# A change to a kernel

A Trainium2 kernel in Tile.

## The inputs

From the reference program:

~~~python
D_MODEL = 2048
BATCH = 1
SEQ = 256
DEPTH = 1
EPS = 1e-6
NEG = -1e30
Q_BLOCK = 128
MLA_HEADS = 8
MLA_Q_LORA = 512
MLA_KV_LORA = 256
MLA_NOPE = 128
MLA_ROPE = 64
MLA_V = 128
ROPE_THETA = 10000.0
NSA_HEADS = 16
NSA_GROUPS = 2
NSA_HPG = NSA_HEADS // NSA_GROUPS
NSA_DK = 64
CMP_LEN = 32
CMP_STRIDE = 16
CMP_HIDDEN = 128
SLC_LEN = 64
SLC_TOPK = 16
WINDOW = 512
FORCE_SCORE = 1e4
MIX_WIDTH = MLA_HEADS * MLA_V + NSA_HEADS * NSA_DK
IN_SIZES = (MLA_Q_LORA, MLA_KV_LORA, MLA_ROPE, NSA_HEADS * NSA_DK) + (NSA_GROUPS * NSA_DK,) * 6 + (3 * NSA_HEADS,)
IN_COLS = sum(IN_SIZES)
D_FF = -(-8 * D_MODEL // (3 * 256)) * 256
kernel_name = 'hybrid_mla_nsa_parallel_heads'
_drawn_inputs = setup_inputs
def setup_inputs(seed: int = 0) -> dict:
    key = jax.random.key(seed)
    ks = jax.random.split(key, 24)
    f32 = jnp.float32
    def nrm(k, shape, fan_in):
        return jax.random.normal(k, shape, f32) * (fan_in ** -0.5)
    def gain(k, shape):
        return 1.0 + 0.01 * jax.random.normal(k, shape, f32)
    L = DEPTH
    return {
        'x': jax.random.normal(ks[0], (BATCH, SEQ, D_MODEL), f32),
        'attn_norm_g': gain(ks[1], (L, D_MODEL)),
        'w_in': nrm(ks[2], (L, D_MODEL, IN_COLS), D_MODEL),
        'mla_q_norm_g': gain(ks[3], (L, MLA_Q_LORA)),
        'mla_kv_norm_g': gain(ks[4], (L, MLA_KV_LORA)),
        'w_uq': nrm(ks[5], (L, MLA_Q_LORA, MLA_HEADS * (MLA_NOPE + MLA_ROPE)), MLA_Q_LORA),
        'w_uk': nrm(ks[6], (L, MLA_KV_LORA, MLA_HEADS * MLA_NOPE), MLA_KV_LORA),
        'w_uv': nrm(ks[7], (L, MLA_KV_LORA, MLA_HEADS * MLA_V), MLA_KV_LORA),
        'cmp_pos_k': 0.1 * jax.random.normal(ks[8], (L, CMP_LEN, NSA_DK), f32),
        'cmp_pos_v': 0.1 * jax.random.normal(ks[9], (L, CMP_LEN, NSA_DK), f32),
        'w_cmp_k1': nrm(ks[10], (L, CMP_LEN * NSA_DK, CMP_HIDDEN), CMP_LEN * NSA_DK),
        'w_cmp_k2': nrm(ks[11], (L, CMP_HIDDEN, NSA_DK), CMP_HIDDEN),
        'w_cmp_v1': nrm(ks[12], (L, CMP_LEN * NSA_DK, CMP_HIDDEN), CMP_LEN * NSA_DK),
        'w_cmp_v2': nrm(ks[13], (L, CMP_HIDDEN, NSA_DK), CMP_HIDDEN),
        'w_o': nrm(ks[14], (L, MIX_WIDTH, D_MODEL), MIX_WIDTH),
        'ffn_norm_g': gain(ks[15], (L, D_MODEL)),
        'w_gate': nrm(ks[16], (L, D_MODEL, D_FF), D_MODEL),
        'w_up': nrm(ks[17], (L, D_MODEL, D_FF), D_MODEL),
        'w_down': nrm(ks[18], (L, D_FF, D_MODEL), D_FF),
        'final_norm_g': gain(ks[19], (D_MODEL,)),
    }
def setup_inputs(seed=0):
    import zlib
    import numpy as np
    out = dict(_drawn_inputs(seed))
    spreads = {}
    factors = {'attn_norm_g': 8.0,
     'mla_q_norm_g': 8.0,
     'mla_kv_norm_g': 8.0,
     'cmp_pos_k': 8.0,
     'ffn_norm_g': 30.265,
     'final_norm_g': 33.868,
     'cmp_pos_v': 8.0}
    for name, (base, spread) in spreads.items():
        noise = np.random.default_rng([zlib.crc32(name.encode()), seed]).standard_normal(out[name].shape)
        drawn = base * np.exp(spread * noise) if base else spread * noise
        out[name] = jnp.asarray(drawn.astype(out[name].dtype))
    for name, factor in factors.items():
        out[name] = (out[name] * factor).astype(out[name].dtype)
    return out
~~~

## The kernel

This version passes the check below.

~~~python
from contextlib import ExitStack
import numpy as np
import concourse.bass as bass
import concourse.tile as tile
from concourse import mybir
from concourse._compat import with_exitstack
F32 = mybir.dt.float32
F32R = mybir.dt.float32r
BF16 = mybir.dt.bfloat16
AF = mybir.ActivationFunctionType
ALU = mybir.AluOpType
AX = mybir.AxisListType
P = 128
S = 256
D = 2048
KD = D // P
FF = 5632
NF = FF // P
NFH = NF // 2
EPS = 1e-6
NEG = -1e30
C_Q, C_KV, C_KR, C_NQ = 0, 512, 768, 832
C_KC, C_VC, C_KS, C_VS, C_KW, C_VW, C_G = 1856, 1984, 2112, 2240, 2368, 2496, 2624
G1W = 880
KSW = 544
MLA_SCALE = 192.0 ** -0.5
NSA_SCALE = 0.125
def program():
    s = [("w", ("g1", k)) for k in range(KD)]
    def w(*keys):
        return [("w", k) for k in keys]
    def A(name, i):
        return [(name, i, 0), (name, i, 1)]
    s += [("rb0",)] + w(("q", 0, 0)) + [("gates",)] + w(("q", 0, 1), ("w1k", 0), ("q", 1, 0))
    s += [("rope_k",)] + w(("w1k", 1), ("q", 1, 1), ("w1v", 0), ("cq", 0, 0))
    s += [("ck",)] + w(("w1v", 1), ("cq", 0, 1))
    extra = [A("cq", 1), A("cq", 2), A("cq", 3), A("ckv", 0), A("ckv", 1), [("uk", 0)],
             [("uk", 1), ("uv", 0), ("uv", 1)], [("uq", 0), ("uq", 1), ("uq", 2)],
             [("woN", 0, 0), ("uq", 3), ("woN", 0, 1)]]
    after = {(0, 3): [("cv",)], (3, 0): [("ssq", "q")], (3, 2): [("rb", "q")],
             (5, 0): [("ssq", "kv")], (5, 1): [("rb", "kv")], (8, 0): [("rope", 0), ("rope", 1)]}
    for p in range(9):
        d = (A("q", p + 2) if p + 2 < 8 else []) + extra[p]
        if p < 8:
            s += [("qk", p, 0)]
        if p > 1:
            s += [("pvc", p - 2)]
        for i, k in enumerate(d):
            s += w(k) + after.get((p, i), [])
            if i == 0 and p > 0:
                s += [("t", p - 1, 0)]
            if i == 1:
                if p < 8:
                    s += [("qk", p, 1)]
                if p > 0:
                    s += [("pv", p - 1, 0), ("t", p - 1, 1), ("tc", p - 1)]
            if i == 2 and p > 0:
                s += [("pv", p - 1, 1)]
    s += [("mqk", 0), ("pvc", 7)]
    extra = [[("woN", 0, 2), ("woN", 0, 3)]]
    for dg in range(1, 4):
        extra += [([("uq", 3 + dg)] if dg < 3 else []) + [("woN", dg, 0), ("woN", dg, 1)],
                  [("woN", dg, 2), ("woN", dg, 3)]]
    for m in range(1, 8):
        d = extra[m - 1]
        s += [("mqk", m)] + w(d[0]) + [("mt", m - 1)] + w(*d[1:]) + [("mpv", m - 1)]
    s += [("mt", 7)] + w(("woM", 0, 0)) + [("mpv", 7)] + w(("woM", 0, 1), ("woM", 0, 2), ("woM", 0, 3))
    for dg in range(1, 4):
        s += w(("woM", dg, 0), ("woM", dg, 1)) + [("tp", dg - 1)] + w(("woM", dg, 2), ("woM", dg, 3))
    for h in range(2):
        for f in range(h * NFH, (h + 1) * NFH):
            if f == 0:
                s += w(("gate", 0, 0), ("up", 0, 0)) + [("tp", 3)] + w(("gate", 1, 0), ("up", 1, 0))
                s += [("rb2",)] + w(("gate", 0, 1), ("up", 0, 1), ("gate", 1, 1), ("up", 1, 1))
            elif f > 1:
                s += w(*A("gate", f), *A("up", f))
        s += [("w", ("down", h, dg, j)) for dg in range(4) for j in range(NFH // 2)]
    return s
def plan():
    return [k[1] for k in program() if k[0] == "w"]
def width(key):
    return G1W if key[0] == "g1" else 1024
class Stream:
    DMA_AHEAD = 3
    SPLIT_AHEAD = 2
    def __init__(self, nc, pool, order, src):
        self.nc, self.pool, self.order, self.src = nc, pool, order, src
        self.raw, self.done = {}, {}
        self.nd = self.ns = self.nu = 0
        self.cuts = {0: (0, 368, G1W)}
        self.apart = {}
    def _dma(self, upto):
        while self.nd < min(upto, len(self.order)):
            i = self.nd
            w = width(self.order[i])
            t = self.pool.tile([P, 1024], F32, tag="wraw", name=f"wraw{i}", bufs=self.DMA_AHEAD)
            cut = self.cuts.get(i, (0, w))
            for c0, c1 in zip(cut, cut[1:]):
                self.nc.sync.dma_start(t[:, c0:c1], self.src(i)[:, c0:c1])
            self.raw[i] = t
            self.nd += 1
    def _split(self, upto):
        nc = self.nc
        while self.ns < min(upto, len(self.order)):
            i = self.ns
            self._dma(i + 1)
            raw = self.raw.pop(i)
            if self.order[i][0] in ("w1k", "w1v"):
                self.done[i] = raw
            else:
                w = width(self.order[i])
                if i in self.apart:
                    hi, lo = (self.apart[i].tile([P, 1024], F32R, name=f"w{n}{i}") for n in ("hi", "lo"))
                else:
                    hi, lo = (self.pool.tile([P, 1024], F32R, tag=f"w{n}", name=f"w{n}{i}", bufs=3)
                              for n in ("hi", "lo"))
                cut = self.cuts.get(i, (0, w))
                for c0, c1 in zip(cut, cut[1:]):
                    nc.scalar.copy(hi[:, c0:c1], raw[:, c0:c1])
                    nc.vector.tensor_sub(lo[:, c0:c1], raw[:, c0:c1], hi[:, c0:c1].bitcast(F32))
                self.done[i] = (hi, lo)
            self.ns += 1
    def get(self, key):
        i = self.nu
        assert self.order[i] == key, (self.order[i], key)
        self.nu += 1
        self._dma(i + self.DMA_AHEAD)
        self._split(i + self.SPLIT_AHEAD)
        return self.done.pop(i)
@with_exitstack
def layer_kernel(ctx: ExitStack, tc: tile.TileContext, a: dict, out: bass.AP):
    nc = tc.nc
    order = plan()
    i_w = [i for i, k in enumerate(order) if k[0] != "g1"][0]
    def wsrc(i):
        return a["g1"][i] if i < i_w else a["w"][i - i_w]
    cp = ctx.enter_context(tc.tile_pool(name="consts", bufs=1))
    wp = ctx.enter_context(tc.tile_pool(name="weights", bufs=1))
    W = Stream(nc, wp, order, wsrc)
    gcols = cp.tile([P, 38], F32, name="gcols")
    identb = cp.tile([P, P], BF16, name="identb")
    maskb = cp.tile([P, 2, P], BF16, name="maskb")
    cst1 = cp.tile([P, 544], F32, name="cst1")
    ident, maskf, w2 = cst1[:, 0:128], cst1[:, 128:256], cst1[:, 256:384]
    VM = cst1[:, 384:448].rearrange("p (t h c) -> p t h c", t=2, h=2)
    VV = cst1[:, 448:512].rearrange("p (t h c) -> p t h c", t=2, h=2)
    posk, posv = cst1[:, 512:528], cst1[:, 528:544]
    cst2 = cp.tile([P, 640], F32, name="cst2")
    perm, cosT, sinT = cst2[:, 0:128], cst2[:, 128:384], cst2[:, 384:640]
    dummy = cp.tile([P, 2], F32, name="dummy")
    half = cp.tile([P, 2], F32, name="half")
    ones = cp.tile([P, 1], F32, name="ones")
    x = cp.tile([P, 2, D], F32, name="x")
    RB = cp.tile([P, S], F32, name="RB")
    RBq = cp.tile([P, S], F32, name="RBq")
    RBkv = cp.tile([P, S], F32, name="RBkv")
    rstd = cp.tile([P, 4, 2], F32, name="rstd")
    ssq = cp.tile([P, 2, 2, 4], F32, name="ssq")
    gates = cp.tile([P, 2, 48], F32, name="gates")
    oT = cp.tile([P, 16, 2, S], F32R, name="oT")
    nc.gpsimd.memset(half, -0.5)
    nc.gpsimd.memset(ones, 1.0)
    nc.sync.dma_start(gcols, a["gcols"])
    nc.scalar.activation(dummy, half, AF.Exp)
    def rms_rstd(dst, ss, n):
        nc.vector.tensor_scalar(dst, ss, 1.0 / n, EPS, op0=ALU.mult, op1=ALU.add)
        nc.gpsimd.tensor_tensor(dst, dst, half, op=ALU.pow)
    def bcast_rows(dst, col, ps):
        for t in range(2):
            nc.tensor.transpose(ps[:, t * P:(t + 1) * P], col[:, t:t + 1].to_broadcast([P, P]), ident)
        nc.scalar.copy(dst, ps[:, 0:S])
    def mmA(ps, hi, lo, act, start, stop):
        nc.tensor.matmul(ps[0:hi.shape[1], :], hi, act, start=start, stop=False)
        nc.tensor.matmul(ps[0:hi.shape[1], 0:S], lo, act[:, 0, :], start=False, stop=stop)
    def mm3(ps, hi, lo, act, start, stop):
        nc.tensor.matmul(ps, hi, act[:, 0, :], start=start, stop=False)
        nc.tensor.matmul(ps, hi, act[:, 1, :], start=False, stop=False)
        nc.tensor.matmul(ps, lo, act[:, 0, :], start=False, stop=stop)
    ps = ctx.enter_context(tc.tile_pool(name="ps", bufs=1, space=bass.MemoryType.PSUM))
    def bank(tag, name):
        return ps.tile([P, 512], F32, tag=tag, name=name, bufs=2 if tag in ("ds", "PT") else 1)
    def bank2(name):
        return ps.tile([P, 2, 512], F32, tag="S1", name=name)
    ctx.enter_context(tc.manual_schedule(engines={mybir.EngineType.PE}))
    steps = iter(program())
    att = ctx.enter_context(ExitStack())
    hp = ctx.enter_context(tc.tile_pool(name="hT", bufs=1))
    ap = att.enter_context(tc.tile_pool(name="att", bufs=1))
    def square_sum(t, i):
        sq = ap.tile([P, 512], F32, tag="scr", name="sq", bufs=3)
        nc.scalar.activation(sq, x[:, t, i * 512:(i + 1) * 512], AF.Square, accum_out=ssq[:, 0, t, i:i + 1])
    def evac(pt, rb, name, rows=P, tag="u"):
        u = ap.tile([P, S], F32, tag=tag, name=f"u_{name}", bufs=2 if tag == "u" else 1)
        nc.vector.tensor_mul(u[:rows], pt[:rows, 0:S], rb[:rows])
        return u
    def evac2(pt, rb, name):
        u = ap.tile([P, 2, S], F32, tag="scr", name=f"u_{name}", bufs=3)
        nc.vector.tensor_mul(u, pt.rearrange("p (a c) -> p a c", a=2), rb[:, None, :].to_broadcast([P, 2, S]))
        return u
    hT = hp.tile([P, KD, 2, S], F32R, tag="big", name="hT")
    KS = [ap.tile([P, KSW], F32R, name=f"KS{g}") for g in range(2)]
    KA = [ap.tile([P, KSW], F32R, name=f"KA{g}") for g in range(2)]
    ps_k = [bank("ds", "ps_kc"), bank("ds", "ps_vc"), bank("S0", "ps_krg")]
    s1 = bank2("ps_kskw")
    ps_k += [s1[:, 0, :], s1[:, 1, :]]
    ps_v = [bank("PT", "ps_v0"), bank("PT", "ps_v1")]
    cols = [(0, 128), (128, 256), (256, 368), (368, 496), (496, 624)]
    def after(dst):
        nc.gpsimd.tensor_copy(dst, lo[:, 0:1].bitcast(F32))
    xcs = {}
    for k in range(KD):
        if k in (0, 1, 6, 10):
            c0 = (k + 3) // 4 * 4 if k < 6 else k + 2
            t = xcs[c0] = ap.tile([P, 4, S], F32, tag="xt", name=f"xt{c0}", bufs=2)
            if k == 0:
                nc.sync.dma_start(t[:, 0:1, :], a["xT"][:, 0:1, :])
                W._dma(1)
                nc.sync.dma_start(t[:, 1:4, :], a["xT"][:, 1:4, :])
            else:
                after(t[:, 0, 0:1])
                nc.sync.dma_start(t, a["xT"][:, c0:c0 + 4, :])
        xc = xcs[k - k % 4]
        if k == 3:
            after(cst1[:, 0:1])
            nc.sync.dma_start(cst1, a["c1"])
        if k in (5, 7, 9, 11):
            i = (k - 5) // 2
            t, xs = i // 2, slice(i % 2 * 1024, i % 2 * 1024 + 1024)
            after(x[:, t, xs.start:xs.start + 1])
            nc.sync.dma_start(x[:, t, xs], a["x"][:, t, xs])
        if k == 13:
            after(cst2[:, 0:1])
            nc.sync.dma_start(cst2, a["c2"])
        if k == 14:
            nc.vector.tensor_copy(identb, ident)
            nc.vector.tensor_copy(maskb, maskf[:, None, :].to_broadcast([P, 2, P]))
            for g in range(2):
                nc.gpsimd.dma_start(KA[g][64:70, :], a["augk"])
            for t in range(2):
                for i in range(4):
                    square_sum(t, i)
            nc.vector.tensor_reduce(ssq[:, 1, :, 0], ssq[:, 0, :, :], axis=AX.X, op=ALU.add)
            rms_rstd(rstd[:, 0, :], ssq[:, 1, :, 0], D)
        nc.scalar.activation(hT[:, k, 0, :], xc[:, k % 4, :], AF.Copy, scale=gcols[:, k:k + 1])
        nc.vector.scalar_tensor_tensor(hT[:, k, 1, :], xc[:, k % 4, :], gcols[:, k:k + 1],
                                       hT[:, k, 0, :].bitcast(F32), op0=ALU.mult, op1=ALU.subtract)
        assert next(steps) == ("w", ("g1", k))
        hi, lo = W.get(("g1", k))
        st, sp = k == 0, k == KD - 1
        for pt, (c0, c1) in zip(ps_k, cols):
            mm3(pt[0:c1 - c0, 0:S], hi[:, c0:c1], lo[:, c0:c1], hT[:, k], st, sp)
        for t in range(2):
            h_, l_ = hT[:, k, 0, t * P:(t + 1) * P], hT[:, k, 1, t * P:(t + 1) * P]
            nc.tensor.matmul(ps_v[t][:, 0:S], h_, hi[:, 624:880], start=st, stop=False)
            nc.tensor.matmul(ps_v[t][:, 0:S], h_, lo[:, 624:880], start=False, stop=False)
            nc.tensor.matmul(ps_v[t][:, 0:S], l_, hi[:, 624:880], start=False, stop=sp)
    assert next(steps) == ("rb0",)
    bcast_rows(RB, rstd[:, 0, :], bank("O", "ps_rb"))
    kc = evac(ps_k[0], RB, "kc")
    vc = evac(ps_k[1], RB, "vc")
    krg = evac(ps_k[2], RB, "krg", rows=112, tag="krg")
    def blocks_of(src, pos, name):
        t = ap.tile([P, 768], F32, tag="e", name=f"bl_{name}", bufs=4)
        bl = t[:, 0:512].rearrange("p (j g c) -> p j g c", j=16, g=2)
        k2 = t[:, 512:768].rearrange("p (g m) -> p g m", g=2)
        nc.gpsimd.memset(t[:, 0:512], 0.0)
        for g in range(2):
            for l in range(2):
                nc.scalar.copy(k2[64 * l:64 * l + 64, g, :], src[64 * g:64 * g + 64, l:S:2])
        for g in range(2):
            for j in (0, 8):
                nc.gpsimd.tensor_tensor(bl[:, j:j + 8, g, 0:15],
                                        k2[:, g, j:j + 120].rearrange("p (c l) -> p l c", l=8),
                                        pos[:, j:j + 8, None].to_broadcast([P, 8, 15]), op=ALU.add)
        return bl
    def put_keys(u, off, name):
        khi = ap.tile([P, S], F32R, tag="kh", name=f"kh_{name}")
        nc.scalar.copy(khi, u)
        kv = [t.rearrange("p (a c) -> p a c", a=2)[:, :, off:off + P] for t in KS]
        ka = [t.rearrange("p (a c) -> p a c", a=2)[:, :, off:off + P] for t in KA]
        for g in range(2):
            r = slice(64 * g, 64 * g + 64)
            hv = khi[r].bitcast(F32).rearrange("p (a c) -> p a c", a=2)
            uv = u[r].rearrange("p (a c) -> p a c", a=2)
            nc.vector.tensor_copy(kv[g][0:64], hv)
            nc.scalar.copy(kv[g][64:128], hv)
            nc.vector.tensor_sub(ka[g][0:64], uv, hv)
    bl = {"k": blocks_of(kc, posk, "k"), "v": blocks_of(vc, posv, "v")}
    put_keys(evac(ps_k[3], RB, "ks"), 0, "ks")
    put_keys(evac(ps_k[4], RB, "kw"), P, "kw")
    VH = ap.tile([P, 2, 4, 2, 64], F32R, name="VH")
    VL = ap.tile([P, 2, 4, 2, 64], F32R, name="VL")
    for t in range(2):
        vf = ap.tile([P, S], F32, tag="u", name=f"vf{t}", bufs=2)
        nc.vector.tensor_scalar(vf, ps_v[t][:, 0:S], rstd[:, 0, t:t + 1], None, op0=ALU.mult)
        vf4 = vf.rearrange("p (b c) -> p b c", b=4)
        nc.scalar.copy(VH[:, t, :, 0, :], vf4)
        nc.scalar.copy(VH[:, t, :, 1, :], VH[:, t, :, 0, :].bitcast(F32))
        nc.vector.tensor_sub(VL[:, t, :, 0, :], vf4, VH[:, t, :, 0, :].bitcast(F32))
        nc.vector.tensor_copy(VL[:, t, :, 1, :], VL[:, t, :, 0, :].bitcast(F32))
    def do_gates():
        gp = bank("S0", "ps_g")
        for t in range(2):
            nc.tensor.transpose(gp[:, t * P:t * P + 112], krg[0:112, t * P:(t + 1) * P], ident[0:112, 0:112])
        nc.scalar.activation(gates, gp[:, 0:S].rearrange("p (t c) -> p t c", t=2)[:, :, 64:112], AF.Exp, scale=-1.0)
        nc.vector.tensor_scalar(gates, gates, 1.0, None, op0=ALU.add)
        nc.vector.reciprocal(gates, gates)
    VCS = [ap.tile([80, 2, 64], F32R, name=f"VCS{g}") for g in range(2)]
    PCT = [ap.tile([80, 512], F32R, name=f"PCT{i}") for i in range(2)]
    for t in VCS + PCT:
        nc.gpsimd.memset(t.bitcast(F32), 0.0)
    st = {}
    def compress_hidden(which, j, w):
        if j == 0:
            st["h" + which] = bank("PT", f"ps_h{which}")
        for jj in range(8):
            nc.tensor.matmul(st["h" + which][:, 0:32], w[:, jj * P:(jj + 1) * P], bl[which][:, 8 * j + jj, :, :],
                             start=j == 0 and jj == 0, stop=j == 1 and jj == 7)
        if j == 1:
            e = ap.tile([P, 32], F32, tag="he", name=f"he{which}")
            hs = ap.tile([P, 32], F32, tag="hs" + which, name=f"hs{which}")
            hid = st["h" + which][:, 0:32]
            nc.scalar.activation(e, hid, AF.Exp, scale=-1.0)
            nc.vector.tensor_scalar(e, e, 1.0, None, op0=ALU.add)
            nc.vector.reciprocal(e, e)
            nc.vector.tensor_mul(hs, hid, e)
            st["hs" + which] = hs
    def compress_keys():
        o = st["hk"][:, 256:512]
        nc.tensor.matmul(o[0:64, 0:32], w2[:, 0:64], st["hsk"], start=True, stop=True)
        for g in range(2):
            src = o[0:64, 16 * g:16 * g + 16]
            nc.scalar.copy(KS[g][0:64, 256:272], src)
            nc.scalar.copy(KS[g][64:128, 256:272], src)
            nc.vector.tensor_sub(KA[g][0:64, 256:272], src, KS[g][0:64, 256:272].bitcast(F32))
    def compress_values():
        o = st["hv"][:, 256:512]
        for g in range(2):
            nc.tensor.matmul(o[0:16, 64 * g:64 * g + 64], st["hsv"][:, 16 * g:16 * g + 16], w2[:, 64:128],
                             start=True, stop=True)
            src = o[0:16, 64 * g:64 * g + 64]
            for r in (0, 64):
                for d in range(2):
                    nc.scalar.copy(VCS[g][r:r + 16, d, :], src)
            for d in range(2):
                nc.vector.tensor_sub(VCS[g][32:48, d, :], src, VCS[g][0:16, d, :].bitcast(F32))
    def nsa_q(p, pt):
        qs = ap.tile([P, 2, S], F32R, tag="qs", name=f"qs{p}", bufs=2)
        qa = ap.tile([P, 2, S], F32R, tag="qa", name=f"qa{p}", bufs=2)
        nc.gpsimd.dma_start(qa[64:70], a["augq"][:, 2 * p:2 * p + 2, :])
        u = evac(pt, RB, f"q{p}")
        nc.scalar.copy(qs[0:64, 0, :], u[0:64])
        nc.scalar.copy(qs[64:128, 1, :], u[64:128])
        nc.vector.tensor_sub(qs[64:128, 0, :], u[0:64], qs[0:64, 0, :].bitcast(F32))
        nc.vector.tensor_sub(qs[0:64, 1, :], u[64:128], qs[64:128, 1, :].bitcast(F32))
        nc.gpsimd.tensor_copy(qa[0:64, 0, :], qs[0:64, 0, :].bitcast(F32))
        nc.scalar.copy(qa[0:64, 1, :], qs[64:128, 1, :].bitcast(F32))
        st["q", p] = qs, qa
    def nsa_scores(p, hh):
        g, h = p // 4, 2 * p + hh
        qs, qa = st["q", p]
        if hh == 0:
            st["sc", p] = ap.tile([P, 2, 2, 16], F32, tag="sc", name=f"sc{p}", bufs=2)
        sc = st["sc", p]
        s0 = bank("S0", f"s0_{h}")
        s1 = bank2(f"s1_{h}")
        q0, q1 = slice(0, P), slice(P, S)
        nc.tensor.matmul(s0[:, 0:272], qs[:, hh, q0], KS[g][:, 0:272], start=True, stop=False)
        nc.tensor.matmul(s0[:, 0:272], qa[0:70, hh, q0], KA[g][0:70, 0:272], start=False, stop=False)
        nc.tensor.matmul(s0[:, 0:256], identb, maskb, start=False, stop=True)
        nc.tensor.matmul(s1[:, 0, 0:272], qs[:, hh, q1], KS[g][:, 0:272], start=True, stop=False)
        nc.tensor.matmul(s1[:, 0, 0:272], qa[0:70, hh, q1], KA[g][0:70, 0:272], start=False, stop=True)
        nc.tensor.matmul(s1[:, 1, 0:256], qs[:, hh, q1], KS[g][:, 272:528], start=True, stop=False)
        nc.tensor.matmul(s1[:, 1, 0:256], qa[0:70, hh, q1], KA[g][0:70, 272:528], start=False, stop=False)
        nc.tensor.matmul(s1[:, 1, 0:256], identb, maskb, start=False, stop=True)
        nm = ap.tile([P, 2, 2], F32, tag="nm", name=f"nm{h}", bufs=2)
        ls = ap.tile([P, 2, 2], F32, tag="ls", name=f"ls{h}", bufs=2)
        v0 = s0[:, 0:256].rearrange("p (r k) -> p r k", r=2)
        v1 = s1[:, :, 0:256].rearrange("p b (r k) -> p r b k", r=2)
        nc.vector.tensor_reduce(nm[:, 0, :], v0, axis=AX.X, op=ALU.max)
        nc.vector.tensor_reduce(nm[:, 1, :], v1, axis=AX.XY, op=ALU.max)
        nc.vector.tensor_scalar(nm, nm, -NSA_SCALE, None, op0=ALU.mult)
        nc.vector.tensor_add(sc[:, 0, hh, :], s0[:, 256:272], VM[:, 0, 0, :])
        nc.vector.tensor_add(sc[:, 1, hh, :], s1[:, 0, 256:272], VM[:, 1, 0, :])
        e = ap.tile([P, 768], F32, tag="e", name=f"e{h}", bufs=4)
        for r in range(2):
            nc.scalar.activation(e[:, r * P:(r + 1) * P], v0[:, r, :], AF.Exp, bias=nm[:, 0, r:r + 1],
                                 scale=NSA_SCALE, accum_out=ls[:, 0, r:r + 1])
        for r in range(2):
            ev = e[:, S + r * S:S + (r + 1) * S].rearrange("p (b k) -> p b k", b=2)
            nc.scalar.activation(ev, v1[:, r, :, :], AF.Exp, bias=nm[:, 1, r:r + 1],
                                 scale=NSA_SCALE, accum_out=ls[:, 1, r:r + 1])
        nc.vector.reciprocal(ls, ls)
        nc.vector.tensor_mul(ls, ls, gates[:, :, 3 * h + 1:3 * h + 3])
        for r in range(2):
            w = e[:, r * P:(r + 1) * P]
            nc.vector.tensor_scalar(w, w, ls[:, 0, r:r + 1], None, op0=ALU.mult)
            w = e[:, S + r * S:S + (r + 1) * S]
            nc.vector.tensor_scalar(w, w, ls[:, 1, r:r + 1], None, op0=ALU.mult)
        st["e", p, hh] = e
        if hh == 1:
            mc = ap.tile([P, 2, 2], F32, tag="mc", name=f"mc{p}", bufs=2)
            lc = ap.tile([P, 2, 2], F32, tag="lc", name=f"lc{p}", bufs=2)
            nc.vector.tensor_reduce(mc, sc, axis=AX.X, op=ALU.max)
            nc.gpsimd.tensor_tensor(sc, sc, mc[:, :, :, None].to_broadcast([P, 2, 2, 16]), op=ALU.subtract)
            nc.scalar.activation(sc, sc, AF.Exp, scale=NSA_SCALE)
            nc.vector.tensor_reduce(lc, sc, axis=AX.X, op=ALU.add)
            nc.vector.reciprocal(lc, lc)
            nc.vector.tensor_mul(lc, lc, gates[:, :, 6 * p:6 * p + 6:3])
            nc.gpsimd.tensor_tensor(sc, sc, VV, op=ALU.mult)
            nc.gpsimd.tensor_tensor(sc, sc, lc[:, :, :, None].to_broadcast([P, 2, 2, 16]), op=ALU.mult)
    def nsa_transpose(p, r):
        ph = ap.tile([P, 2, 384], F32R, tag="ph", name=f"ph{p}_{r}", bufs=2)
        pl = ap.tile([P, 2, 384], F32R, tag="pl", name=f"pl{p}_{r}", bufs=2)
        for hh in range(2):
            pt = bank("PT", f"pt{p}_{r}_{hh}")
            e = st["e", p, hh]
            for i, c in enumerate((r * P, S + r * S, S + r * S + P)):
                nc.tensor.transpose(pt[:, i * P:(i + 1) * P], e[:, c:c + P], ident)
            nc.scalar.copy(ph[:, hh, :], pt[:, 0:384])
            nc.vector.tensor_sub(pl[:, hh, :], pt[:, 0:384], ph[:, hh, :].bitcast(F32))
        st["pt", p, r] = ph, pl
    def nsa_pv(p, r):
        g = p // 4
        if r == 0:
            st["o"] = ps.tile([P, 2, S], F32, tag="O", name=f"o{p}")
        o = st["o"]
        ph, pl = st["pt", p, r]
        for c in range(2):
            vh = VH[:, c, 2 * r + g].rearrange("p a d -> p (a d)")
            vl = VL[:, c, 2 * r + g].rearrange("p a d -> p (a d)")
            cs = slice(0, S) if c == 0 else slice(S, 384)
            oo = o if c == 0 else o[:, :, P:S]
            nc.tensor.matmul(oo, vh, ph[:, :, cs], start=r == 0 and c == 0, stop=False)
            nc.tensor.matmul(oo, vl, ph[:, :, cs], start=False, stop=False)
            nc.tensor.matmul(oo, vh, pl[:, :, cs], start=False, stop=False)
    def cmp_transpose(p):
        sc = st["sc", p]
        pc = bank("ds" if p < 7 else "S0", f"pc{p}")
        for hh in range(2):
            for t in range(2):
                nc.tensor.transpose(pc[0:16, hh * S + t * P:hh * S + (t + 1) * P], sc[:, t, hh, :], ident)
        q = PCT[p % 2]
        nc.scalar.copy(q[0:16, :], pc[0:16, :])
        nc.vector.tensor_copy(q[32:48, :], q[0:16, :].bitcast(F32))
        nc.vector.tensor_sub(q[64:80, :], pc[0:16, :], q[0:16, :].bitcast(F32))
    def cmp_pv(p):
        g, o = p // 4, st["o"]
        nc.tensor.matmul(o, VCS[g].rearrange("p a d -> p (a d)"), PCT[p % 2].rearrange("p (a c) -> p a c", a=2),
                         start=False, stop=True)
        for hh in range(2):
            rr = slice(64 * hh, 64 * hh + 64)
            nc.scalar.copy(oT[rr, 8 + p, 0, :], o[rr, hh, :])
            nc.vector.tensor_sub(oT[rr, 8 + p, 1, :], o[rr, hh, :], oT[rr, 8 + p, 0, :].bitcast(F32))
    cqT = ap.tile([P, 4, 2, S], F32R, name="cqT")
    ckvT = ap.tile([P, 2, 2, S], F32R, tag="xt", name="ckvT", bufs=2)
    sqs = ap.tile([P, 2, S], F32, tag="xt", name="sqs", bufs=2)
    KRH = ap.tile([P, S], F32R, name="KRH")
    KRL = ap.tile([P, S], F32R, name="KRL")
    QR = oT[:, 4:8]
    def split(dh, dl, u, eng=nc.vector):
        nc.scalar.copy(dh, u)
        eng.tensor_sub(dl, u, dh.bitcast(F32))
    def latent(pt, dst, i, gi, name):
        u = evac(pt, RB, name)
        g = gcols[:, gi:gi + 1]
        if i == 0:
            nc.scalar.activation(sqs[:, 0, :], u, AF.Square)
        else:
            nc.scalar.activation(sqs[:, 1, :], u, AF.Square)
            nc.vector.tensor_add(sqs[:, 0, :], sqs[:, 0, :], sqs[:, 1, :])
        nc.scalar.activation(dst[:, i, 0, :], u, AF.Copy, scale=g)
        nc.vector.scalar_tensor_tensor(dst[:, i, 1, :], u, g, dst[:, i, 0, :].bitcast(F32),
                                       op0=ALU.mult, op1=ALU.subtract)
    def latent_sum(name):
        which, n = (1, 512) if name == "q" else (2, 256)
        sp = bank("ds", f"ps_ss{name}")
        for t in range(2):
            nc.tensor.matmul(sp[:, t:t + 1], sqs[:, 0, t * P:(t + 1) * P], ones, start=True, stop=True)
        rms_rstd(rstd[:, which, :], sp[:, 0:2], n)
    def latent_rows(name):
        which, rb = (1, RBq) if name == "q" else (2, RBkv)
        bcast_rows(rb, rstd[:, which, :], bank("ds", f"ps_rb{name}"))
    def rope_key():
        rp = bank("S0", "ps_ropek")
        nc.tensor.matmul(rp[0:64, 0:S], perm[0:64, 0:64], krg[0:64], start=True, stop=True)
        t = ap.tile([P, S], F32, tag="u", name="rt_k", bufs=2)
        nc.vector.tensor_mul(t[0:64], rp[0:64, 0:S], sinT[0:64])
        nc.gpsimd.tensor_mul(krg[0:64], krg[0:64], cosT[0:64])
        nc.gpsimd.tensor_add(t[0:64], krg[0:64], t[0:64])
        split(KRH[0:64], KRL[0:64], t[0:64])
        nc.scalar.copy(KRH[64:128], KRH[0:64].bitcast(F32))
        nc.vector.tensor_copy(KRL[64:128], KRL[0:64].bitcast(F32))
    def rope_queries(j):
        u = st["qr", j]
        if j == 0:
            st["rope"] = bank2("ps_ropeq")
        rp = st["rope"][:, j, :]
        nc.tensor.matmul(rp, perm, u.rearrange("p a c -> p (a c)"), start=True, stop=True)
        rp = rp.rearrange("p (a c) -> p a c", a=2)
        b = [P, 2, S]
        nc.vector.tensor_mul(rp, rp, sinT[:, None, :].to_broadcast(b))
        nc.gpsimd.tensor_mul(u, u, cosT[:, None, :].to_broadcast(b))
        nc.vector.tensor_add(u, rp, u)
        q = QR[:, 2 * j:2 * j + 2]
        nc.scalar.copy(q[0:64, :, 0, :], u[0:64])
        nc.scalar.copy(q[64:128, :, 1, :], u[64:128])
        nc.vector.tensor_sub(q[64:128, :, 0, :], u[0:64], q[0:64, :, 0, :].bitcast(F32))
        nc.vector.tensor_sub(q[0:64, :, 1, :], u[64:128], q[64:128, :, 1, :].bitcast(F32))
    def mla_scores(m):
        hh, qn, qr = m % 2, st["qn", m], QR[:, m // 2]
        sb = bank("S0", f"ms_{m}")
        hr = slice(64 * hh, 64 * hh + 64)
        for t, sv in ((0, sb[:, 0:P]), (1, sb[:, P:384])):
            q_ = slice(t * P, (t + 1) * P)
            n = (t + 1) * P
            nc.tensor.matmul(sv, qn[:, 0, q_], KN[:, m, 0, 0:n], start=True, stop=False)
            nc.tensor.matmul(sv, qn[:, 0, q_], KN[:, m, 1, 0:n], start=False, stop=False)
            nc.tensor.matmul(sv, qn[:, 1, q_], KN[:, m, 0, 0:n], start=False, stop=False)
            nc.tensor.matmul(sv, qr[:, hh, q_], KRH[:, 0:n], start=False, stop=False)
            nc.tensor.matmul(sv, qr[hr, hh, q_], KRL[hr, 0:n], start=False, stop=False)
            nc.tensor.matmul(sv[:, n - P:n], identb, maskb[:, 0, :], start=False, stop=True)
        nm = ap.tile([P, 2, 2], F32, tag="nm", name=f"mnm{m}", bufs=2)
        ls = ap.tile([P, 2, 2], F32, tag="ls", name=f"mls{m}", bufs=2)
        nc.vector.tensor_reduce(nm[:, 0, 0:1], sb[:, 0:P], axis=AX.X, op=ALU.max)
        nc.vector.tensor_reduce(nm[:, 0, 1:2], sb[:, P:384], axis=AX.X, op=ALU.max)
        nc.vector.tensor_scalar(nm[:, 0, :], nm[:, 0, :], -MLA_SCALE, None, op0=ALU.mult)
        e = ap.tile([P, 768], F32, tag="e", name=f"me{m}", bufs=4)
        for t, c in ((0, slice(0, P)), (1, slice(P, 384))):
            nc.scalar.activation(e[:, c], sb[:, c], AF.Exp, bias=nm[:, 0, t:t + 1], scale=MLA_SCALE,
                                 accum_out=ls[:, 0, t:t + 1])
        nc.vector.reciprocal(ls[:, 0, :], ls[:, 0, :])
        for t, c in ((0, slice(0, P)), (1, slice(P, 384))):
            nc.vector.tensor_scalar(e[:, c], e[:, c], ls[:, 0, t:t + 1], None, op0=ALU.mult)
        st["me", m] = e
    def mla_transpose(m):
        e = st["me", m]
        pt = bank("PT", f"mpt{m}")
        for i in range(3):
            nc.tensor.transpose(pt[:, i * P:(i + 1) * P], e[:, i * P:(i + 1) * P], ident)
        ph = ap.tile([P, 2, 384], F32R, tag="ph", name=f"mph{m}", bufs=2)
        pl = ap.tile([P, 2, 384], F32R, tag="pl", name=f"mpl{m}", bufs=2)
        split(ph[:, 0, :], pl[:, 0, :], pt[:, 0:384])
        st["mp", m] = ph, pl
    def mla_pv(m):
        ph, pl = st["mp", m]
        o = ps.tile([P, 2, S], F32, tag="O", name=f"mo{m}")
        mc = slice(m * P, (m + 1) * P)
        for c in range(2):
            cs = slice(0, S) if c == 0 else slice(S, 384)
            oo = o[:, 0, :] if c == 0 else o[:, 0, P:S]
            nc.tensor.matmul(oo, VMM[:, c, 0, mc], ph[:, 0, cs], start=c == 0, stop=False)
            nc.tensor.matmul(oo, VMM[:, c, 1, mc], ph[:, 0, cs], start=False, stop=False)
            nc.tensor.matmul(oo, VMM[:, c, 0, mc], pl[:, 0, cs], start=False, stop=c == 1)
        split(oT[:, m, 0, :], oT[:, m, 1, :], o[:, 0, :])
    def transpose_x(dg):
        for k2 in range(2):
            tp = bank("S0" if k2 == 0 else "O", f"tp{dg}_{k2}")
            for kk in range(2):
                k = 4 * dg + 2 * k2 + kk
                for t in range(2):
                    nc.tensor.transpose(tp[:, kk * S + t * P:kk * S + (t + 1) * P], x[:, t, k * P:(k + 1) * P], ident)
            for kk in range(2):
                k = 4 * dg + 2 * k2 + kk
                g = gcols[:, 16 + k:17 + k]
                src = tp[:, kk * S:(kk + 1) * S]
                nc.scalar.activation(h2T[:, k, 0, :], src, AF.Copy, scale=g)
                nc.vector.scalar_tensor_tensor(h2T[:, k, 1, :], src, g, h2T[:, k, 0, :].bitcast(F32),
                                               op0=ALU.mult, op1=ALU.subtract)
    def w_in_block(key, w):
        name, i, j = key
        hi, lo = w
        if j == 0:
            st["in"] = bank("O" if (name, i) == ("q", 0) else "ds", f"ps_{name}{i}")
        for kk in range(8):
            k, c = 8 * j + kk, slice(kk * P, (kk + 1) * P)
            mm3(st["in"][:, 0:S], hi[:, c], lo[:, c], hT[:, k], k == 0, k == KD - 1)
        if j == 1:
            if name == "q":
                nsa_q(i, st["in"])
            elif name == "cq":
                latent(st["in"], cqT, i, 32 + i, f"cq{i}")
            else:
                latent(st["in"], ckvT, i, 36 + i, f"ckv{i}")
    def w_uk(j, w):
        hi, lo = w
        for i in range(2):
            m = 4 * j + 2 * i
            pt = bank("ds", f"ps_kn{m}")
            for b in range(2):
                for k in range(2):
                    c = slice((4 * i + 2 * b + k) * P, (4 * i + 2 * b + k + 1) * P)
                    mm3(pt[:, b * S:(b + 1) * S], hi[:, c], lo[:, c], ckvT[:, k], k == 0, k == 1)
            u = evac2(pt, RBkv, f"kn{m}")
            split(KN[:, m:m + 2, 0, :], KN[:, m:m + 2, 1, :], u, nc.gpsimd)
    def w_uv(j, w):
        hi, lo = w
        for t in range(2):
            pt = bank("ds", f"ps_mv{j}{t}")
            for k in range(2):
                h_, l_ = ckvT[:, k, 0, t * P:(t + 1) * P], ckvT[:, k, 1, t * P:(t + 1) * P]
                wh, wl = hi[:, k * 512:(k + 1) * 512], lo[:, k * 512:(k + 1) * 512]
                nc.tensor.matmul(pt, h_, wh, start=k == 0, stop=False)
                nc.tensor.matmul(pt, h_, wl, start=False, stop=False)
                nc.tensor.matmul(pt, l_, wh, start=False, stop=k == 1)
            vf = ap.tile([P, 512], F32, tag="scr", name=f"mvf{j}{t}", bufs=3)
            cs = slice(j * 512, (j + 1) * 512)
            nc.scalar.activation(vf, pt, AF.Copy, scale=rstd[:, 2, t:t + 1])
            split(VMM[:, t, 0, cs], VMM[:, t, 1, cs], vf, nc.gpsimd)
    def w_uq(j, w):
        hi, lo = w
        pt = bank("ds" if j < 3 else "PT", f"ps_uq{j}")
        for b in range(2):
            for k in range(4):
                c = slice((4 * b + k) * P, (4 * b + k + 1) * P)
                mm3(pt[:, b * S:(b + 1) * S], hi[:, c], lo[:, c], cqT[:, k], k == 0, k == 3)
        u = evac2(pt, RBq, f"uq{j}")
        if j < 2:
            st["qr", j] = u
        else:
            for b in range(2):
                m = 2 * (j - 2) + b
                qn = ap.tile([P, 2, S], F32R, tag="qa" if b else "qs", name=f"qn{m}", bufs=2)
                split(qn[:, 0, :], qn[:, 1, :], u[:, b, :])
                st["qn", m] = qn
    def w_o(key, w):
        name, dg, j = key
        hi, lo = w
        c0 = 2 * j + (8 if name == "woN" else 0)
        if j == 0:
            if dg % 2 == 0:
                st["wo"] = [bank("ds", f"{name}{dg}_{t}") for t in range(2)]
            else:
                b = bank2(f"{name}{dg}")
                st["wo"] = [b[:, 0, :], b[:, 1, :]]
        pts = st["wo"]
        for k in range(2):
            wh, wl = hi[:, k * 512:(k + 1) * 512], lo[:, k * 512:(k + 1) * 512]
            for t in range(2):
                h_, l_ = oT[:, c0 + k, 0, t * P:(t + 1) * P], oT[:, c0 + k, 1, t * P:(t + 1) * P]
                first, last = j == 0 and k == 0, j == 3 and k == 1
                nc.tensor.matmul(pts[t], h_, wh, start=first, stop=False)
                nc.tensor.matmul(pts[t], h_, wl, start=False, stop=False)
                nc.tensor.matmul(pts[t], l_, wh, start=False, stop=last)
        if j == 3:
            for t in range(2):
                xs = x[:, t, dg * 512:(dg + 1) * 512]
                nc.vector.tensor_add(xs, xs, pts[t])
            if name == "woM":
                for t in range(2):
                    square_sum(t, dg)
    KN = VMM = h2T = None
    for step in steps:
        op, args = step[0], step[1:]
        if op == "w":
            key = args[0]
            n = key[0]
            if n == "gate":
                break
            if n == "uk" and KN is None:
                big = hp.tile([P, KD, 2, S], F32R, tag="big", name="kn_v")
                KN = big[:, 0:8]
                VMM = big[:, 8:16].rearrange("p (t s a) h c -> p t s (a h c)", t=2, s=2)
            if n == "woM" and h2T is None:
                h2T = hp.tile([P, KD, 2, S], F32R, tag="big", name="h2T")
            w = W.get(key)
            if n in ("q", "cq", "ckv"):
                w_in_block(key, w)
            elif n in ("w1k", "w1v"):
                compress_hidden(n[2], key[1], w)
            elif n in ("woN", "woM"):
                w_o(key, w)
            else:
                {"uk": w_uk, "uv": w_uv, "uq": w_uq}[n](key[1], w)
        else:
            {"gates": do_gates, "rope_k": rope_key, "ck": compress_keys, "cv": compress_values,
             "ssq": latent_sum, "rb": latent_rows, "rope": rope_queries, "qk": nsa_scores, "t": nsa_transpose,
             "pv": nsa_pv, "tc": cmp_transpose, "pvc": cmp_pv, "mqk": mla_scores, "mt": mla_transpose,
             "mpv": mla_pv, "tp": transpose_x}[op](*args)
    def gate_up(key, w):
        n, f, j = key
        hi, lo = w
        if j == 0:
            st[n, f] = bank("ds" if n == "gate" else "PT", f"{n}{f}")
        for kk in range(8):
            k, c = 8 * j + kk, slice(kk * P, (kk + 1) * P)
            mmA(st[n, f], hi[:, c], lo[:, c], h2T[:, k], k == 0, k == KD - 1)
    while step[0] == "w":
        gate_up(step[1], W.get(step[1]))
        step = next(steps)
    transpose_x(*step[1:])
    nc.vector.tensor_reduce(ssq[:, 1, :, 0], ssq[:, 0, :, :], axis=AX.X, op=ALU.add)
    rms_rstd(rstd[:, 3, :], ssq[:, 1, :, 0], D)
    att.close()
    fp = ctx.enter_context(tc.tile_pool(name="ffn", bufs=1))
    aT = fp.tile([P, NFH, 2, S], F32R, name="aT")
    gfin = fp.tile([P, D], F32, name="gfin")
    nc.gpsimd.dma_start(gfin, a["gfin"])
    W.apart = {len(order) - 2: fp, len(order) - 1: fp}
    def next_weights(*key):
        assert next(steps) == ("w", key)
        return W.get(key)
    def activate(h, f):
        t2 = fp.tile([P, 2, S], F32, tag="t2", name=f"t2_{h}_{f}", bufs=2)
        u = fp.tile([P, 2, S], F32, tag="gu", name=f"u_{h}_{f}", bufs=2)
        sl = fp.tile([P, S], F32, tag="sl", name=f"sl_{h}_{f}", bufs=2)
        for b, n in enumerate(("gate", "up")):
            pt = st[n, h * NFH + f]
            nc.scalar.copy(t2[:, b, :], pt[:, S:])
            nc.vector.tensor_add(t2[:, b, :], pt[:, 0:S], t2[:, b, :])
        nc.gpsimd.tensor_mul(u, t2, RB[:, None, :].to_broadcast([P, 2, S]))
        nc.scalar.activation(sl, u[:, 0, :], AF.Silu)
        nc.vector.tensor_mul(u[:, 1, :], sl, u[:, 1, :])
        split(aT[:, f, 0, :], aT[:, f, 1, :], u[:, 1, :])
    for h in range(2):
        done = 0
        while done < NFH:
            step = next(steps)
            if step[0] == "rb2":
                bcast_rows(RB, rstd[:, 3, :], bank2("ps_rb2")[:, 0, :])
                continue
            n, f, j = step[1]
            gate_up(step[1], W.get(step[1]))
            if (n, j) == ("up", 1):
                activate(h, f - h * NFH)
                done += 1
        for dg in range(4):
            if dg % 2 == 0:
                dn = bank2(f"dn{h}_{dg}")
                pts = [dn[:, 0, :], dn[:, 1, :]]
            else:
                pts = [bank("S0", f"dn{h}_{dg}_0"), bank("O", f"dn{h}_{dg}_1")]
            last = h == 1 and dg == 3
            ntile = NFH // 2
            def down(t, j, w):
                hi, lo = w
                for k in range(2):
                    f = 2 * j + k
                    wh, wl = hi[:, k * 512:(k + 1) * 512], lo[:, k * 512:(k + 1) * 512]
                    h_, l_ = aT[:, f, 0, t * P:(t + 1) * P], aT[:, f, 1, t * P:(t + 1) * P]
                    nc.tensor.matmul(pts[t], h_, wh, start=f == 0, stop=False)
                    nc.tensor.matmul(pts[t], h_, wl, start=False, stop=False)
                    nc.tensor.matmul(pts[t], l_, wh, start=False, stop=f == NFH - 1)
            held = []
            for j in range(ntile):
                w = next_weights("down", h, dg, j)
                down(0, j, w)
                if last and j >= ntile - 4:
                    held.append((j, w))
                else:
                    down(1, j, w)
            for t in range(2):
                if t == 1:
                    for j, w in held:
                        down(1, j, w)
                xs = x[:, t, dg * 512:(dg + 1) * 512]
                nc.vector.tensor_add(xs, xs, pts[t])
                if h == 0:
                    continue
                sq = fp.tile([P, 512], F32, tag="sq", name=f"fsq{dg}{t}", bufs=2)
                nc.scalar.activation(sq, xs, AF.Square, accum_out=ssq[:, 0, t, dg:dg + 1])
                if not last:
                    nc.gpsimd.tensor_mul(xs, xs, gfin[:, dg * 512:(dg + 1) * 512])
                    continue
                r = rstd[:, 0, t:t + 1]
                nc.vector.tensor_reduce(ssq[:, 1, t, 1:2], ssq[:, 0, t, :], axis=AX.X, op=ALU.add)
                nc.vector.tensor_scalar(r, ssq[:, 1, t, 1:2], 1.0 / D, EPS, op0=ALU.mult, op1=ALU.add)
                nc.gpsimd.tensor_tensor(r, r, half[:, 0:1], op=ALU.pow)
                for c0, c1 in ((0, 512), (512, 1024), (1024, 1536), (1536, 2048)):
                    xv = x[:, t, c0:c1]
                    if c0 == 1536:
                        nc.vector.scalar_tensor_tensor(xv, xv, r, gfin[:, c0:c1], op0=ALU.mult, op1=ALU.mult)
                    elif c0 == 512:
                        nc.scalar.activation(xv, xv, AF.Copy, scale=r)
                    else:
                        nc.vector.tensor_scalar(xv, xv, r, None, op0=ALU.mult)
                    nc.sync.dma_start(out[0, t * P:(t + 1) * P, c0:c1], xv)
def _chunks(w, k0, k1, c0, c1):
    return w[k0 * P:k1 * P, c0:c1].reshape(k1 - k0, P, c1 - c0).transpose(1, 0, 2).reshape(P, -1)
def _pack(inp):
    w_in, w_o = inp["w_in"][0], inp["w_o"][0]
    g1 = np.concatenate([w_in[:, C_KC:C_KC + 128], w_in[:, C_VC:C_VC + 128], w_in[:, C_KR:C_KR + 64],
                         w_in[:, C_G:C_G + 48], w_in[:, C_KS:C_KS + 128], w_in[:, C_KW:C_KW + 128],
                         w_in[:, C_VS:C_VS + 128], w_in[:, C_VW:C_VW + 128]], axis=1).reshape(KD, P, G1W)
    uq = inp["w_uq"][0].reshape(512, 8, 192)
    uqs = [uq[:, 2 * j:2 * j + 2, 128:].reshape(512, 128) for j in range(4)] + [uq[:, m, :128] for m in range(8)]
    uk, uv = inp["w_uk"][0], inp["w_uv"][0]
    w1 = {n: inp["w_cmp_" + n + "1"][0].reshape(16, P, P).transpose(1, 0, 2).reshape(P, 2048) for n in "kv"}
    order = [k for k in plan() if k[0] != "g1"]
    w = np.empty((len(order), P, 1024), np.float32)
    base = {"q": C_NQ, "cq": C_Q, "ckv": C_KV}
    for i, k in enumerate(order):
        n = k[0]
        if n in base:
            c = base[n] + k[1] * P
            w[i] = _chunks(w_in, 8 * k[2], 8 * k[2] + 8, c, c + P)
        elif n in ("w1k", "w1v"):
            w[i] = w1[n[2]][:, k[1] * 1024:(k[1] + 1) * 1024]
        elif n == "uk":
            w[i] = np.concatenate([_chunks(uk, 0, 2, m * P, (m + 1) * P) for m in range(4 * k[1], 4 * k[1] + 4)], 1)
        elif n == "uv":
            w[i] = _chunks(uv, 0, 2, 512 * k[1], 512 * k[1] + 512)
        elif n == "uq":
            w[i] = np.concatenate([_chunks(uqs[b], 0, 4, 0, P) for b in (2 * k[1], 2 * k[1] + 1)], 1)
        elif n == "woN":
            w[i] = _chunks(w_o, 8 + 2 * k[2], 10 + 2 * k[2], 512 * k[1], 512 * k[1] + 512)
        elif n == "woM":
            w[i] = _chunks(w_o, 2 * k[2], 2 * k[2] + 2, 512 * k[1], 512 * k[1] + 512)
        elif n in ("gate", "up"):
            w[i] = _chunks(inp["w_" + n][0], 8 * k[2], 8 * k[2] + 8, k[1] * P, (k[1] + 1) * P)
        elif n == "down":
            r = k[1] * NFH + 2 * k[3]
            w[i] = _chunks(inp["w_down"][0], r, r + 2, 512 * k[2], 512 * k[2] + 512)
        else:
            raise ValueError(k)
    return g1, w
def _round12(v):
    m, e = np.frexp(v.astype(np.float64))
    return np.ldexp(np.rint(m * 4096.0) / 4096.0, e)
def _constants():
    t = np.arange(S)
    c = {"ident": np.eye(P, dtype=np.float32)}
    pm = np.zeros((P, P), np.float32)
    for m in range(P):
        pm[(m // 64) * 64 + (m + 32) % 64, m] = 1.0
    c["perm"] = pm
    qi, ki = np.meshgrid(np.arange(P), np.arange(P), indexing="ij")
    c["maskf"] = np.where(ki <= qi, 0.0, NEG).astype(np.float32)
    inv = np.float32(10000.0) ** (-np.arange(0, 64, 2, dtype=np.float32) / np.float32(64))
    ang = t.astype(np.float32)[:, None] * inv[None, :]
    co, si = np.cos(ang).T.astype(np.float32), np.sin(ang).T.astype(np.float32)
    c["cosT"] = np.concatenate([co] * 4, 0)
    c["sinT"] = np.concatenate([-si, si] * 2, 0)
    ce = 16 * np.arange(16) + 31
    valid = (ce[None, :] <= t[:, None]) & (np.arange(16) < 15)[None, :]
    vm = np.where(valid, 0.0, NEG)
    vm[:, 15] = -3e38
    def tok(v):
        v = v.astype(np.float32).reshape(2, P, 1, 16).transpose(1, 0, 2, 3)
        return np.ascontiguousarray(np.broadcast_to(v, (P, 2, 2, 16)))
    c["VM"], c["VV"] = tok(vm), tok(valid)
    pos = np.zeros(KSW)
    pos[0:128] = pos[128:256] = np.arange(128)
    pos[256:272] = ce
    pos[272:400] = pos[400:528] = np.arange(128, 256)
    one = np.ones(KSW)
    c["augk"] = np.stack([pos, one, one, pos, one, one]).astype(np.float32)
    slope = (np.float32(2.0) ** (np.float32(-8.0) * np.arange(1, 17, dtype=np.float32) / np.float32(16)))
    slope = 8.0 * slope.astype(np.float64)
    sh = _round12(slope)
    sl = slope - sh
    rows = []
    for s_ in (sh, sl):
        st = -s_[:, None] * t[None, :]
        sth = _round12(st)
        rows += [np.broadcast_to(s_[:, None], (16, S)), sth, st - sth]
    c["augq"] = np.stack(rows).astype(np.float32)
    return c
def kernel(**inputs):
    import concourse.bacc as _bacc
    import concourse.tile as _tile
    from concourse.bass_utils import run_bass_kernel_spmd as _run
    inp = {k: np.asarray(v) for k, v in inputs.items()}
    arr = _constants()
    arr["g1"], arr["w"] = _pack(inp)
    x0 = inp["x"][0]
    arr["xT"] = x0.T.reshape(KD, P, S).transpose(1, 0, 2)
    arr["x"] = x0.reshape(2, P, D).transpose(1, 0, 2)
    arr["gcols"] = np.concatenate([inp[n][0].reshape(-1, P).T for n in
                                   ("attn_norm_g", "ffn_norm_g", "mla_q_norm_g", "mla_kv_norm_g")], 1)
    for n in "kv":
        arr["pos" + n] = inp["cmp_pos_" + n][0].reshape(16, P).T
    arr["w2"] = np.concatenate([inp["w_cmp_k2"][0], inp["w_cmp_v2"][0]], 1)
    arr["gfin"] = np.broadcast_to(inp["final_norm_g"][None, :], (P, D))
    pv = [np.ascontiguousarray(arr.pop(n)).reshape(P, -1) for n in
          ("ident", "maskf", "w2", "VM", "VV", "posk", "posv", "perm", "cosT", "sinT")]
    arr["c1"], arr["c2"] = np.concatenate(pv[:7], 1), np.concatenate(pv[7:], 1)
    arr = {k: np.ascontiguousarray(v) for k, v in arr.items()}
    nc = _bacc.Bacc("TRN2", target_bir_lowering=False, num_devices=1)
    aps = {k: nc.dram_tensor(f"in_{k}_dram", v.shape, mybir.dt.from_np(v.dtype), kind="ExternalInput").ap()
           for k, v in arr.items()}
    out = nc.dram_tensor("out_0_dram", (1, S, D), mybir.dt.from_np(np.dtype("float32")), kind="ExternalOutput").ap()
    with _tile.TileContext(nc, schedule_with_timeline_sim=True) as tc:
        layer_kernel(tc, aps, out)
    r = _run(nc, [{f"in_{k}_dram": v for k, v in arr.items()}], core_ids=[0])
    return r.results[0]["out_0_dram"]
~~~

## The check

Each version is built for the chip and then run in the instruction-level simulator with its race detector on. The run must end, and the outputs must be finite and agree with the reference within bounds. A version can fail by a data race, a semaphore race, a deadlock, NaN or inf, wrong values, a read of memory that it has not written, or a refusal by the build. The simulator fills memory that was never written with NaN and refuses most reads of bytes that still belong to an earlier tile. Tile gives a tile its slot at its first write; tiles of one tag take their slots in the order in which the code first writes them, while other ready work may be reordered; a deadlock over slots is found when the kernel is built. The race detector takes semaphore waits and drains, with what follows from them, as order. Queue order serves between TensorE's matmuls and transposes, except in the row-tile case below; on another engine it does not order a compute instruction's write after an earlier compute instruction's read, whatever the distance. It also counts as data races, when nothing orders them, two engines on one PSUM bank and 32-partition quadrant, reads included; two matmuls from different row tiles of one tiling mode into one bank and quadrant; and two Pool instructions in which different Q7 cores both read or both write the same 16 partitions, the cores being counted from each operand's start partition. Most reads of SBUF or PSUM bytes last written under another tensor's name are refused, padding included.

## Change 1, to the kernel above

~~~diff
--- before.py
+++ after.py
@@ -37,33 +37,39 @@
     extra = [A("cq", 1), A("cq", 2), A("cq", 3), A("ckv", 0), A("ckv", 1), [("uk", 0)],
              [("uk", 1), ("uv", 0), ("uv", 1)], [("uq", 0), ("uq", 1), ("uq", 2)],
              [("woN", 0, 0), ("uq", 3), ("woN", 0, 1)]]
-    after = {(0, 3): [("cv",)], (3, 0): [("ssq", "q")], (3, 2): [("rb", "q")],
-             (5, 0): [("ssq", "kv")], (5, 1): [("rb", "kv")], (8, 0): [("rope", 0), ("rope", 1)]}
+    after = {(0, 3): [("cv",)], (3, 0): [("ssq", "q")], (3, 3): [("rb", "q")],
+             (5, 0): [("ssq", "kv")], (5, 1): [("rb", "kv")], (8, 0): [("rope", 0)], (8, 1): [("rope", 1)]}
+    late = []
     for p in range(9):
         d = (A("q", p + 2) if p + 2 < 8 else []) + extra[p]
         if p < 8:
             s += [("qk", p, 0)]
-        if p > 1:
-            s += [("pvc", p - 2)]
+        s += late
+        late = []
         for i, k in enumerate(d):
-            s += w(k) + after.get((p, i), [])
+            s += w(k)
             if i == 0 and p > 0:
-                s += [("t", p - 1, 0)]
+                s += [("t", p - 1, 0), ("tc", p - 1)]
             if i == 1:
                 if p < 8:
                     s += [("qk", p, 1)]
                 if p > 0:
-                    s += [("pv", p - 1, 0), ("t", p - 1, 1), ("tc", p - 1)]
+                    s += [("t", p - 1, 1)]
             if i == 2 and p > 0:
-                s += [("pv", p - 1, 1)]
-    s += [("mqk", 0), ("pvc", 7)]
+                s += [("pv", p - 1, 0)]
+                late = [("pv", p - 1, 1), ("pvc", p - 1)]
+            if i == 3:
+                s += late[:1]
+                late = late[1:]
+            s += after.get((p, i), [])
+    s += [("mqk", 0)] + late
     extra = [[("woN", 0, 2), ("woN", 0, 3)]]
     for dg in range(1, 4):
         extra += [([("uq", 3 + dg)] if dg < 3 else []) + [("woN", dg, 0), ("woN", dg, 1)],
                   [("woN", dg, 2), ("woN", dg, 3)]]
     for m in range(1, 8):
         d = extra[m - 1]
-        s += [("mqk", m)] + w(d[0]) + [("mt", m - 1)] + w(*d[1:]) + [("mpv", m - 1)]
+        s += w(d[0]) + [("mqk", m), ("mt", m - 1)] + w(*d[1:]) + [("mpv", m - 1)]
     s += [("mt", 7)] + w(("woM", 0, 0)) + [("mpv", 7)] + w(("woM", 0, 1), ("woM", 0, 2), ("woM", 0, 3))
     for dg in range(1, 4):
         s += w(("woM", dg, 0), ("woM", dg, 1)) + [("tp", dg - 1)] + w(("woM", dg, 2), ("woM", dg, 3))
@@ -338,6 +344,7 @@
         for g in range(2):
             nc.tensor.matmul(o[0:16, 64 * g:64 * g + 64], st["hsv"][:, 16 * g:16 * g + 16], w2[:, 64:128],
                              start=True, stop=True)
+        for g in range(2):
             src = o[0:16, 64 * g:64 * g + 64]
             for r in (0, 64):
                 for d in range(2):
@@ -436,7 +443,7 @@
             nc.tensor.matmul(oo, vh, pl[:, :, cs], start=False, stop=False)
     def cmp_transpose(p):
         sc = st["sc", p]
-        pc = bank("ds" if p < 7 else "S0", f"pc{p}")
+        pc = bank("O", f"pc{p}")
         for hh in range(2):
             for t in range(2):
                 nc.tensor.transpose(pc[0:16, hh * S + t * P:hh * S + (t + 1) * P], sc[:, t, hh, :], ident)
@@ -609,7 +616,7 @@
             split(VMM[:, t, 0, cs], VMM[:, t, 1, cs], vf, nc.gpsimd)
     def w_uq(j, w):
         hi, lo = w
-        pt = bank("ds" if j < 3 else "PT", f"ps_uq{j}")
+        pt = bank("ds" if j < 3 else "S0" if j == 3 else "PT", f"ps_uq{j}")
         for b in range(2):
             for k in range(4):
                 c = slice((4 * b + k) * P, (4 * b + k + 1) * P)
~~~

### Trace

1. The hunks, in order.
- 1a, `after` table: ("rb","q") moves from (3,2) to (3,3); ("rope",1) moves to (8,1); `after` steps now come last at each index. Touches tags "ds", "S1", RBq, QR.
- 1b, p loop: ("tc",p-1) moves to i==0, ("pv",p-1,0) to i==2; ("pv",p-1,1) and ("pvc",p-1) go through `late`. Touches "O", "PT", "ph", "pl", "e", "sc", PCT, VCS.
- 1c, m loop: `w(d[0])` now precedes ("mqk",m). Touches "S0", "PT", "qs", "qa", "ds", "S1".
- 1d, `compress_values`: both matmuls are traced before the copies.
- 1e, `cmp_transpose`: pc moves to tag "O".
- 1f, `w_uq`: j==3 uses tag "S0".

2. The new order, by hand. len(d) is 4 for p=0..4, 3 for p=5, 6, 7, 8.
- p=0: qk00, q2/0, q2/1, qk01, cq1/0, cq1/1, cv.
- p=1: qk10, q3/0, t00, tc0, q3/1, qk11, t01, cq2/0, pv00, cq2/1, pv01; late=[pvc0].
- p=2: qk20, pvc0, q4/0, t10, tc1, and so on.
- p=5: qk50, pvc3, q7/0, t40, tc4, ssq kv, q7/1, qk51, t41, rb kv, uk0, pv40; late=[pv41, pvc4].
- p=6: qk60, pv41, pvc4, uk1, t50, tc5, uv0, qk61, t51, uv1, pv50.
- p=7: qk70, pv51, pvc5, uq0, t60, tc6, uq1, qk71, t61, uq2, pv60.
- p=8: pv61, pvc6, woN00, t70, tc7, rope0, uq3, t71, rope1, woN01, pv70; then mqk0, pv71, pvc7.
Every pv and pvc appears once. The sequence of "w" keys is unchanged, so `plan()` and `_pack` agree with `W.get`.

3. Tag "O" has one slot (`bufs=2 if tag in ("ds", "PT") else 1`). Does pc{p} wait for a tile whose readers come later on TensorE? Sequence: pc0 (p=1, i=0), o0 (pv00), pvc0 at the head of p=2 reads o0 out, pc1, o1. At p=6, pvc4 precedes tc5; at p=8, pvc6 precedes tc7, and pv70 follows it. pc's readers are the ScalarE copy and the `tensor_sub` into `q[64:80, :]`, which need no later matmul. pc and o are both 2048 bytes per partition. `st["o"]` is replaced at pv(p,0) only after pvc(p-1). mo0 follows pvc7. No cycle on "O".

4. Does tc(p-1) at i==0 read a finished sc? The gating in `if hh == 1:` belongs to qk(p-1,1), traced one round earlier. sc has two slots: sc_p is first written at qk(p,0) and needs sc_{p-2}, read by tc(p-2) in round p-1. PCT[p%2] is written by tc(p) in round p+1 and read by pvc(p) at the head of p+2, before tc(p+2) in round p+3. VCS comes from cv at (0,3), ahead of pvc0. All ordered.

5. Tag "e", 4 slots. t(p-1,0) and t(p-1,1) read both e(p-1,·). qk(p,1) is traced before t(p-1,1): live are e(p-1,0), e(p-1,1), e(p,0), e(p,1), exactly 4. qk(p+1,0) needs e(p-1,0), released by t(p-1,1). At the start, e01 is the fourth tile after bl_k, bl_v, e00; e10 takes bl_k's slot, read long before. me0 needs a slot after t71 has freed round 7. It fits.

6. Tags "ph"/"pl", 2 slots: ph(p,0), ph(p,1) alternate. ph(p,0) is written by t(p,0) in round p+1 and needs ph(p-1,0), read at pv(p-1,0) in round p. ph(p,1) needs pv(p-1,1), at i==3 of round p or the head of p+1, before t(p,1). mph0 at mt0 follows pv70 and pv71. Closed.

7. Tag "ds" without pc. ("ssq","q") at (3,0): ps_q5 is open in one slot, ps_ssq takes the other after cq3's evacuation. `sqs` holds cq0..cq3 by p=2, i=3; ckv0's `latent` overwrites `sqs[:, 0, :]` only at (3,3). ("rb","q") at (3,3) follows ckv0/1 and reads `rstd[:, 1, :]`; RBq is first read at uq0 in p=7. ("rb","kv") at (5,1) precedes uk0. At p=8, woN0_0 and woN0_1 hold both slots until woN03 in m=1. Between them come tc7 ("O"), rope ("S1"), uq3 ("S0"), t7 ("PT"), mqk ("S0"): none takes "ds".

8. uq3 on "S0": the previous tile is s0_15 from qk71, whose readers are VectorE and ScalarE. ms_0 follows `evac2` of uq3. Inside the bank, b=0 finishes its group before b=1 starts; the Trainium skill, "PSUM — Partial Sum Buffer", states that a first matmul clears bits, not data, so the b=0 half survives for the read.

9. Tag "scr", 3 slots, with rope1 moved behind uq3. Sequence: u_uq0, u_uq1, u_uq2, u_uq3, u_uq4. u_uq0 lives to rope0, u_uq1 to rope1. u_uq2 is read by `split` into qn0 ("qs") and qn1 ("qa"). The two "qs" slots hold qs6, qs7; qn0 needs qs6, last read at qk61, and qn1 needs qa6 likewise, so u_uq2 is released. u_uq3 gets a slot from u_uq0 (rope0 precedes it) or u_uq2. Its readers write qn2 and qn3, which need qs7 and qa7, last read at qk71. Free. rope1 uses `st["rope"][:, 1, :]`, allocated at rope0; the next "S1" tile is woN1 at m=2.

10. The m loop against "qs" and "qa". d[0] is woN02 for m=1, uq4 for m=2, woN12 for m=3, uq5 for m=4. For m=2 the TensorE order is now uq4, mqk2, mt1. uq4 writes qn4 (tag "qs") and qn5 (tag "qa"). "qs" holds qn0, qn2: qn0 was read at mqk0, so qn4 takes it. "qa" holds qn1, qn3: qn1 was read at mqk1, traced in m=1, so qn5 takes it. For m=4: uq5 precedes mqk4. qn6 needs a "qs" slot among qn2 (read at mqk2) and qn4; qn2 is free. qn7 needs qn3, read at mqk3 in m=3. mqk2 and mqk3 read qn2, qn3, still intact until then. No wait points forward.

11. uq4 and uq5 on "PT": the live neighbours are mpt0 and earlier, evacuated by `split`. mpt1 follows in the other slot. `mla_pv` writes `oT[:, m]`; for m=4..7 these alias QR, where oT[:, 4+j] is read by mqk 2j and 2j+1. mpv4 follows mqk5 and writes QR[:,0]; mpv7 follows mqk7. woN reads `oT[:, 8..15]`: woN00 needs pvc0, pvc1; woN01 pvc2, pvc3; woN03 needs pvc6, pvc7, traced before m=1. For dg=1, woN10 opens at m=2 after woN03 closed `st["wo"]` in m=1.

12. `compress_values`: `o` lies in ps_hv's "PT" bank. g=0 writes columns 256:320, g=1 columns 320:384, partitions 0:16, each with start and stop. The second start clears bits only, and nothing accumulates afterwards. The copies recompute `src` per g. Tile serializes ScalarE and VectorE on the bank. ps_hv is released at cv in round 0, before t00 needs both "PT" slots.

13. KN and VMM replace hT at uk0, after q7/1 has been traced; no space grows, and PSUM stays at 2+2+1+2+1 = 8 banks.

14. Weighing. No slot cycle, stale read or missing writer was found. The riskiest new access is pc on the single "O" slot, between o tiles that stay open across rounds; it is closed by `s += late` placing pvc(p-2) ahead of ("tc", p-1). The version should pass, with a residual risk of a deadlock found at the build under TensorE's fixed order.

Verdict before the run: it passes the check (chance of passing: 84 in 100).

### Result

The version passed the check.

## Why change 1 passed

A near version read memory that it had not written, or went out of bounds:

~~~text
RuntimeError: Attempt to read data for sbuf tensor RBkv_72 (id: 17) accessed memory that's uninitialized
~~~

From that version to this one:

~~~diff
--- before.py
+++ after.py
@@ -39,5 +39,5 @@
              [("woN", 0, 0), ("uq", 3), ("woN", 0, 1)]]
     after = {(0, 3): [("cv",)], (3, 0): [("ssq", "q")], (3, 3): [("rb", "q")],
-             (5, 0): [("ssq", "kv")], (5, 2): [("rb", "kv")], (8, 0): [("rope", 0)], (8, 1): [("rope", 1)]}
+             (5, 0): [("ssq", "kv")], (5, 1): [("rb", "kv")], (8, 0): [("rope", 0)], (8, 1): [("rope", 1)]}
     late = []
     for p in range(9):
~~~

The weak place is the `after` table, whose steps follow `w(k)` of the same index, both before the change and after it. At p=5, `d` is q7/0, q7/1, uk0, and `w(k)` is emitted before the `after` steps of its index.

`w_uk` reads RBkv through `evac2(pt, RBkv, f"kn{m}")`. The only writer of RBkv is `bcast_rows`, called from `latent_rows`. With `(5, 1): [("rb", "kv")]` that write is traced after q7/1, qk51 and t41, and before `("uk", 0)` at index 2. Tile builds its dependencies from traced order, so the multiply waits for the ScalarE copy. ("ssq","kv") at (5,0) has filled `rstd[:, 2, :]` before that.

The near version has `(5, 2)`. There `w(("uk", 0))` is traced first and ("rb","kv") follows it, so the first access to RBkv is a read. That is the message: "RBkv_72 ... accessed memory that's uninitialized". The message names the tensor, not the instruction; the reader is likely the `tensor_mul` for kn0. The rule, a writer traced before the first reader, comes from the code and the message. On a chip KN for heads 0 to 3 would be scaled by stale bytes (not run).

The second risk, pc on the single "O" slot, is closed by `s += late`, which traces pvc(p-2) before ("tc", p-1).

The trace in hindsight. Step 7 decided it: "("rb","kv") at (5,1) precedes uk0" is the line the near version breaks. Steps 3, 5, 6, 9 and 10 closed the slot chains correctly.

Step 11, "mpv4 follows mqk5 and writes QR[:,0]" is right, but step 14 ranks pc as "the riskiest new access"; the near run failed at RBkv instead, a ranking, not a count. Step 12, "before t00 needs both "PT" slots", holds: cv ends round 0, t00 is in round 1. One clause is false: step 11 says of uq4 and uq5 that "the live neighbours are mpt0 and earlier". That holds for uq4 only; uq5 is traced at m=4, after mpt1 and mpt2, which `split` evacuates without waiting on a later matmul, so the conclusion stands.

Step 12's serialization of ScalarE and VectorE rested on Tile's behaviour, not on a printed line. The pass settles the deadlock doubt of step 14 for the build; a chip was not run.

To carry over. When a step table such as `after` is re-indexed or its place in the loop body moves, write out the emitted order and confirm for each broadcast tile (RBq, RBkv) that its writer is traced before the weight step that first reads it, noting that `w(k)` precedes the `after` steps of the same index.
